# A change to a kernel

A Trainium2 kernel in raw Bass. Each change is traced through the code before it is run; then its result is given, and at the end why.

## The inputs

From the reference program:

~~~python
D_MODEL = 1024
BATCH = 1
SEQ = 512
DEPTH = 1
GRID_W = 64
CTX_LEN = 256
N_MIX_GROUPS = 4
D_GROUP = D_MODEL // N_MIX_GROUPS
D_MIX = N_MIX_GROUPS * D_GROUP
A_HEADS = 4
A_QK = 32
A_V = D_GROUP // A_HEADS
Q_BLOCK = 128
ROPE_BASE = 10000.0
B_HEADS = 4
B_DIM = D_GROUP // B_HEADS
WIN_R = 8
WIN_C = 16
POOL_SIZES = (2, 4, 8, 16)
POOL_CH = D_GROUP // len(POOL_SIZES)
HY_CH = D_GROUP
HY_ORDER = 2
HY_SHORT = 3
HY_BANDS = 16
HY_EMB = 1 + 2 * HY_BANDS
HY_HIDDEN = 64
HY_SIN_FREQ = 1.0
HY_MIN_DECAY = math.log(1e-2) / 1.5
HY_MAX_DECAY = math.log(1e-2) / 0.3
D_IN = 2 * A_HEADS * 2 * A_QK + A_HEADS * A_V + 3 * B_HEADS * B_DIM + D_GROUP + (HY_ORDER + 1) * HY_CH
N_EXPERTS = 16
N_EXPERT_GROUPS = 4
TOPK_GROUPS = 1
TOP_K = 2
D_EXPERT = 512
EPS = 1e-6
F32 = jnp.float32
ATTN_HEADS = 8
KV_HEADS = 2
Q_PER_KV = ATTN_HEADS // KV_HEADS
HEAD_DIM = 64
D_ATTN = ATTN_HEADS * HEAD_DIM
D_KV = KV_HEADS * HEAD_DIM
WINDOW = 128
BLOCK = 128
NUM_BUCKETS = 32
D_SSM = 512
def setup_inputs(seed=0):
    out = dict(first_inputs(seed))
    for name, value in second_inputs(seed + 1).items():
        if name != "x":
            out[name + "_2"] = value
    return out
def setup_inputs(seed=0):
    import zlib
    import numpy as np
    out = dict(_drawn_inputs(seed))
    spreads = {}
    factors = {'a_lambda': 8.0,
     'b_rpb': 8.0,
     'norm_gain_2': 8.0,
     'b_gate_2': 8.0,
     'attn_sink_2': 8.0,
     'rel_bias_table_2': 3.624,
     'ssm_a_re_2': 64.0,
     'ssm_a_im_2': 47.6,
     'ssm_log_dt_2': 49.744,
     'ssm_b_re_2': 64.0,
     'ssm_b_im_2': 64.0,
     'ssm_c_re_2': 64.0,
     'ssm_c_im_2': 64.0,
     'b_glu_2': 39.57}
    for name, (base, spread) in spreads.items():
        noise = np.random.default_rng([zlib.crc32(name.encode()), seed]).standard_normal(out[name].shape)
        drawn = base * np.exp(spread * noise) if base else spread * noise
        out[name] = jnp.asarray(drawn.astype(out[name].dtype))
    for name, factor in factors.items():
        out[name] = (out[name] * factor).astype(out[name].dtype)
    return out
~~~

## The kernel

This version passes the check below. Parts that the changes do not touch are left out, as marked.

~~~python
from contextlib import ExitStack
import math
import numpy as np
import concourse.bass as bass
from concourse import mybir
F32 = mybir.dt.float32
F32R = mybir.dt.float32r
ALU = mybir.AluOpType
ACT = mybir.ActivationFunctionType
AX_X = mybir.AxisListType.X
P = 128
D = 1024
KD = D // P
T = 512
C = 256
TC = T + C
# ... lines 17 to 19 left out
SLAB = 4096
RING = 3
# ... lines 22 to 41 left out
LIST = TILES_MAX + 1
# ... lines 43 to 63 left out
SLABS_FIRST = [(("ada", 0), 0), (("ada", 1), 1), (("ada", 2), 2), (("ada", 3), 0), (("w_in", 3), 1), (("w_in", 4), 2),
               (("ada", 4), 0), (("ada", 5), 0), (("ada", 6), 0), (("w_in", 0), 1), (("ada", 7), 0), (("w_in", 1), 2),
# ... lines 66 to 76 stand in the diff
    for i in range(n + 1):
# ... lines 78 to 91 left out
    kind = turn[0]
# ... lines 93 to 95 left out
        key = SECOND_CONV[turn[1]]
# ... lines 97 to 124 left out
        self.at, self.released = {}, {}
        self.order = [k for k, _ in units]
        self.by = dict(units)
        assert len(self.by) == len(units)
        count = {"act": 0, "dve": 0}
        for n, (key, engine) in enumerate(units):
# ... lines 131 to 141 left out
Q_SSM = 4
GP = 16
GQ = GP // Q_SSM
CH = 16
STEP = 8
# ... lines 147 to 153 left out
SSM_PARTS = {}
_at = 0
for _name, _n in (("Bb", 2 * 2 * GQ * CH), ("PB", 2 * 2 * GQ * STEP * CH), ("CA", 4 * GQ * (STEP + 1) * CH),
                  ("E", 2 * 2 * GQ * NCH), ("D", 2 * GQ * NCH)):
# ... lines 158 to 169 stand in the diff
        yield i, turn
# ... lines 171 to 175 left out
def units_after_moe():
# ... lines 177 to 179 left out
    u += [(("za", 0), "act"), (("za", 1), "act"), (("zs", 0), "act"), (("zs", 1), "act")]
# ... lines 181 to 201 stand in the diff
        twin = {}
        def sb(name, shape):
            start = nc.sbuf_base
            whole = ctx.enter_context(nc.sbuf_tensor(name, shape, F32))
# ... lines 206 to 208 left out
        def sem(name):
            return ctx.enter_context(nc.semaphore(name))
        PS = ctx.enter_context(nc.psum_tensor("PS", [P, 2 * PSLOTS, 512], F32))
        xT = sb("xT", [P, KD, T])
        hT = sb("hT", [P, KD, TC])
        ring = sb("ring", [P, RING, SLAB])
# ... lines 215 to 233 left out
        def region(start, shape):
            n = int(np.prod(shape))
            assert start + n <= arena.shape[1], (start, shape)
            names = "abcd"[:len(shape)]
            flat = arena[:, start:start + n]
            if len(shape) == 1:
                return flat
            return flat.rearrange(f"p ({' '.join(names)}) -> p {' '.join(names)}",
                                  **{c: s for c, s in zip(names, shape)})
# ... lines 243 to 341 left out
        at = [0]
        def after(*shape):
            r = region(at[0], list(shape))
            at[0] += int(np.prod(shape))
            return r
        u_T, u_perm = after(4, T), after(4, T)
        z_a, z_s = after(4, T), after(4, T)
        attn_at = at[0]
# ... lines 350 to 360 stand in the diff
            flat = ring[:, 0:2].rearrange("p a b -> p (a b)")[:, in_ring[0]:in_ring[0] + n]
# ... lines 362 to 366 left out
        ssm_PB.append(ringed(2, 2 * GQ, STEP * CH))
# ... lines 368 to 378 stand in the diff
        def rounded(x):
# ... lines 380 to 396 stand in the diff
        def R(name):
            a, b = ROW[name]
            return row[:, a:b]
        s_filled = sem("s_filled")
        s_act_read = sem("s_act_read")
        s_dve_read = sem("s_dve_read")
        s_slab = [sem(f"s_slab{j}") for j in range(RING)]
# ... lines 404 to 490 left out
        s_yback = sem("s_yback")
        s_yfull = sem("s_yfull")
        s_gelu = sem("s_gelu")
        s_ssm_out = sem("s_ssm_out")
        s_merged = sem("s_merged")
        s_x3 = sem("s_x3")
        s_final = sem("s_final")
        s_out = sem("s_out")
        s_uscr = sem("s_uscr")
        s_chunk = sem("s_chunk")
        s_w_hi = sem("s_w_hi")
        s_w_lo = sem("s_w_lo")
        s_h_hi, s_h_lo = sem("s_h_hi"), sem("s_h_lo")
        s_z_hi, s_z_lo = sem("s_z_hi"), sem("s_z_lo")
        s_u_hi, s_u_lo = sem("s_u_hi"), sem("s_u_lo")
        s_m_hi, s_m_lo = sem("s_m_hi"), sem("s_m_lo")
# ... lines 507 to 509 left out
        s_M = sem("s_M")
# ... lines 511 to 516 stand in the diff
            s = U.slot(key)
            return PS[:, 2 * s:2 * s + 2, :].rearrange("p a b -> p (a b)")
        def banks_free(eng, key):
            was = U.before(key)
            if was is not None:
                eng.wait_ge(s_act_read if U.by[was] == "act" else s_dve_read, U.released[was])
        def read(eng, key):
            eng.wait_ge(s_act_read if U.by[key] == "act" else s_dve_read, U.released[key])
        def filled(eng, key):
            eng.wait_ge(s_filled, U.full(key))
        def slab(key):
            return ring[:, SLOT_OF[slab_at[key]], :]
        def slab_here(eng, key):
            n = slab_at[key]
            uses = SLOT_OF[0:n + 1].count(SLOT_OF[n])
            eng.wait_ge(s_slab[SLOT_OF[n]], 16 * uses)
# ... lines 533 to 541 stand in the diff
            sp.dma_start(vec[:], vec_d).then_inc(s_small, 16)
# ... lines 543 to 549 left out
            def load(n):
                key = SLABS[n]
                slot = SLOT_OF[n]
# ... lines 553 to 559 stand in the diff
            for n in range(1, 3):
                load(n)
            sp.dma_start(fwd, tab_d["fwd"]).then_inc(s_fwd_in, 16)
            load(3)
            sp.dma_start(xT[:], xT_d).then_inc(s_x, 16)
            sp.dma_start(hT[:, :, T:TC], ctxT_d).then_inc(s_x, 16)
# ... lines 566 to 626 left out
            def load_w2(j):
                e = expert_of(j)
                sp.wait_ge(s_moe_lo[2], 2 * j)
                sp.dma_start(ring[:, 2], moe_d[bass.ds(3 * e + 2, 1)].rearrange("a p c -> p (a c)")).then_inc(s_moe_w[2], 16)
# ... lines 631 to 635 left out
            sp.wait_ge(s_moe_y, tiles)
# ... lines 637 to 642 stand in the diff
            for s in range(STEP):
                for b in range(4):
                    sp.dma_start(groups_of(s, b),
                                 u_scr.rearrange("(a b c) (s k) -> s b c a k", a=8, c=CH, k=NCH)[s, b]).then_inc(s_ug, 16)
            for h in range(GQA_HEADS):
                if h >= 2:
                    sp.wait_ge(s_gmax, QT * (h - 1))
# ... lines 650 to 655 stand in the diff
                    if q:
                        filled(sp, ("sy", q - 1))
                    for s in range(STEP):
# ... lines 659 to 667 stand in the diff
                    sp.dma_start(y_scr.rearrange("(a b c) (s k) -> s b c a k", a=8, c=CH, k=NCH)[s, b],
# ... lines 669 to 676 stand in the diff
            sp.wait_ge(s_out, 16 * KD)
        @block.gpsimd
        def _(pool):
# ... lines 680 to 717 left out
            W = T + 2 * POOL_PAD
# ... lines 719 to 778 left out
            def load_rotations(q):
                pool.dma_start(ssm_E.rearrange("p a b c -> p (a b c)"), prep_at(q, "E")).then_inc(s_ed, 16)
                pool.dma_start(ssm_D.rearrange("p a b -> p (a b)"), prep_at(q, "D")).then_inc(s_ed, 16)
            pool.wait_ge(s_out_pb, 32 * Q_SSM)
            pool.wait_ge(s_out_ca, 16 * Q_SSM)
            pool.wait_ge(s_out_ed, 32 * Q_SSM)
# ... lines 785 to 790 stand in the diff
# ... lines 791 to 793 left out
                if q + 1 < Q_SSM:
# ... lines 795 to 800 stand in the diff
            def then(ins):
                steps[0] += 1
                ins.then_inc(s_act, 1)
                act.wait_ge(s_act, steps[0])
            act.wait_ge(s_small, 64)
            act.wait_ge(s_const, 2)
            nc.scalar.activation(silu_c[:, :, 0], V("c"), ACT.Silu).then_inc(s_silu, 1)
            nc.scalar.activation(silu_c[:, :, 1], V("c_ctx"), ACT.Silu).then_inc(s_silu, 1)
# ... lines 809 to 1034 left out
            nc.scalar.activation(v_g.rearrange("p a b -> p (a b)"), bank(key, 1), ACT.Copy).then_inc(s_act_read, 1)
            for j in range(2):
                copy_unit(("u", j), u_T[:, 2 * j:2 * j + 2], two(("u", j)))
            for name, z in (("za", z_a), ("zs", z_s)):
                for j in range(2):
# ... lines 1040 to 1045 stand in the diff
                    copy_unit(key, ssm_W[:, j].rearrange("p a b -> p (a b)"), both(key))
                elif kind == "kern":
                    filled(act, key)
                    for g2 in range(2):
                        ins = nc.scalar.activation(
                            ssm_K[0:CH].rearrange("p (a b) c -> p a b c", b=2)[:, 2 * j:2 * j + 2, g2],
                            bank(key, g2)[0:CH, 0:2 * LAGS * CH].rearrange("p (a c) -> p a c", a=2), ACT.Copy)
                    ins.then_inc(s_act_read, 1)
                elif kind == "sv":
                    filled(act, key)
                    if q:
                        act.wait_ge(s_ssm_x, 4 * q)
                    for r in range(2):
                        src = bank(key, r).rearrange("p (a k) -> p a k", k=NCH)
                        nc.scalar.activation(ssm_V[:, r, 0:GQ], src[:, 0:GQ], ACT.Copy)
                        ins = nc.scalar.activation(ssm_V[:, r, GQ:, ::-1], src[:, GQ:], ACT.Copy)
                    ins.then_inc(s_act_read, 1)
                else:
                    filled(act, key)
                    for g2 in range(2):
                        for a_ in range(2):
                            dst = hT[:, 2 * q + a_, T:TC].rearrange("p (b g k) -> p b g k", b=2, g=2)[:, :, g2]
                            src = bank(key, g2)[:, 2 * NCH * a_:2 * NCH * a_ + 2 * NCH].rearrange("p (b k) -> p b k", b=2)
                            ins = nc.scalar.activation(dst, src, ACT.Copy)
                    ins.then_inc(s_act_read, 1)
# ... lines 1071 to 1077 stand in the diff
                cols = P * len(window(i % QT))
                if turn[0] == "s":
# ... lines 1080 to 1083 left out
                    nc.scalar.activation(stat[:, i % 8, 5:6], R("sink")[:, h:h + 1], ACT.Exp,
                                         bias=stat[:, i % 8, 0:1]).then_inc(s_sink, 1)
                    nc.scalar.activation(g_prob[:, i % 2, 0:cols], bank(key, 0)[:, 0:cols], ACT.Exp,
                                         bias=stat[:, i % 8, 0:1], accum_out=stat[:, i % 8, 1:2]).then_inc(s_act_read, 1)
                elif turn[0] == "t":
                    filled(act, key)
                    if i >= 1:
# ... lines 1091 to 1128 stand in the diff
                for c in range(2):
                    ins = nc.scalar.activation(glu_s[:, 2 * j + c], bank(key, c), ACT.Sigmoid,
                                               bias=V("b_glu", 2 * j + c, 2 * j + c + 1))
# ... lines 1132 to 1153 stand in the diff
            root(7, rstd[:, 0:T])
        @block.vector
        def _(dve):
            steps = [0]
            def then(ins):
                steps[0] += 1
                ins.then_inc(s_dve, 1)
                dve.wait_ge(s_dve, steps[0])
# ... lines 1162 to 1778 left out
            def states(i):
                q, r = i // ROUNDS, i % ROUNDS
                if q < Q_SSM:
                    if r == 5:
                        turn_back(q)
                    elif r == 6:
# ... lines 1785 to 1790 stand in the diff
                    g_norm(i)
                if i + 1 < n:
                    g_max(i + 1)
# ... lines 1794 to 1865 stand in the diff
                nc.vector.scalar_tensor_tensor(out=hT[:, k, 0:T], in0=xT[:, k], scalar=V("final_gain", k, k + 1),
                                               in1=rstd[:, 0:T], op0=ALU.mult, op1=ALU.mult).then_inc(s_final, 1)
        @block.tensor
        def _(pe):
            def start_unit(key):
                assert key == U.order[units_done[0]], (key, U.order[units_done[0]])
                units_done[0] += 1
                banks_free(pe, key)
            units_done = [0]
            def products(out, pairs, last=False):
                for n, (lhsT, rhs) in enumerate(pairs):
                    ins = nc.tensor.matmul(out, lhsT, rhs, start=(n == 0), stop=(n == len(pairs) - 1))
                if last:
                    ins.then_inc(s_filled, 1)
                return ins
# ... lines 1881 to 2274 left out
            features(("zs", 0), [(w, 2 * P), (w, 3 * P)])
# ... lines 2276 to 2282 stand in the diff
                key = ("wt", q, r)
# ... lines 2284 to 2286 left out
                ins.then_inc(s_filled, 1)
# ... lines 2288 to 2321 left out
            def ssm_sy(q):
# ... lines 2323 to 2325 left out
                pe.wait_ge(s_M, 16 * STEP * (q + 1))
                pe.wait_ge(s_ssm_x, 4 * q + 4)
                for g2 in range(2):
                    rows = slice(64 * g2, 64 * g2 + 64)
                    for gp in range(GQ):
                        g = 2 * (GQ * q + gp) + g2
                        ins = products(bank(key, g2)[:, NCH * gp:NCH * gp + NCH],
                                       [(ssm_M[:, 2 * gp + g2], U_g(g))]
# ... lines 2334 to 2340 stand in the diff
                h, nb = i // QT, i % QT
                rows = slice(64 * (h % 2), 64 * (h % 2) + 64)
# ... lines 2343 to 2348 left out
            for round_, turn in enumerate_rounds(n):
# ... lines 2350 to 2359 left out
                elif turn[0] == "t":
# ... lines 2361 to 2365 left out
                    ins.then_inc(s_filled, 1)
                else:
                    start_unit(key)
                    read(pe, ("g", "t", i))
                    rows = slice(64 * (h % 2), 64 * (h % 2) + 64)
# ... lines 2371 to 2416 stand in the diff
    inv_freq = 10000.0 ** (-np.arange(QKD // 4, dtype=np.float32) / np.float32(QKD // 4))
    ang = np.concatenate([(t // GRID_W).astype(np.float32)[:, None] * inv_freq,
# ... lines 2419 to 2450 left out
def k_major(w, cols):
# ... lines 2452 to 2458 stand in the diff
            out.append(k_major(a["w_in"][0][:, 512 * j:512 * j + 512], 512))
        elif name == "w_out":
            out.append(k_major(a["w_out"][0][:, 512 * j:512 * j + 512], 512))
        elif name == "in2":
            w = a["w_in_2"][0]
            order = np.r_[0:768, 1280:1792, 768:1280, 1792:2304]
# ... lines 2465 to 2472 stand in the diff
        elif name == "out2":
# ... lines 2474 to 2515 left out
    key = np.arange(GRID_W)
# ... lines 2517 to 2522 left out
def kernel(**inputs):
# ... lines 2524 to 2551 left out
    scratch = [nc.dram_tensor(n, (512, T), F32, kind="Internal").ap() for n in ("u_scratch", "y_scratch")]
    scratch.append(nc.dram_tensor("token_list", (P * LIST, 1), I32, kind="Internal").ap())
# ... lines 2554 to 2559 stand in the diff
    r = run(nc, [{f"in_{k}": v for k, v in arrays.items()}], core_ids=[0])
# ... lines 2561 to 2567 left out
~~~

## The check

Each version is built for the chip and then run in the instruction-level simulator with its race detector on. The run must end, and the outputs must be finite and agree with the reference within bounds. A version can fail by a data race, a semaphore race, a deadlock, NaN or inf, wrong values, a read of memory that it has not written, or a refusal by the build. The simulator fills memory that was never written with NaN and refuses most reads of bytes that still belong to an earlier tile.

## Change 1, to the kernel above

~~~diff
--- before.py
+++ after.py
@@ -66,11 +66,11 @@
                (("ada", 8), 0), (("ada", 9), 0), (("w_in", 2), 1), (("ada", 10), 0), (("ada", 11), 0),
                (("w_out", 0), 0), (("w_out", 1), 2)]
 SLABS = ([key for key, _ in SLABS_FIRST]
-         + [("in2", j) for j in range(5)]
-         + [("g", 0), ("mg", 0), ("g", 1), ("g", 2), ("mg", 1), ("g", 3), ("out2", 0), ("out2", 1)])
+         + [("in2", j) for j in range(5)] + [("mg", 0), ("mg", 1), ("out2", 0), ("out2", 1)])
+G_SLABS = [("g", j) for j in range(4)]
 N_BEFORE_MOE = 19
 N_BEFORE_OUT = 17
-SLOT_OF = [slot for _, slot in SLABS_FIRST] + [n % RING for n in range(N_BEFORE_MOE, len(SLABS))]
+SLOT_OF = [slot for _, slot in SLABS_FIRST] + [1, 2, 0, 1, 2] + [2, 0, 1, 2]
 SECOND_CONV = [("u_tr", 1)] + [("fwd", 1, f) for f in range(QT)] + [("inv", 1, c) for c in range(2)]
 def turns(a, n):
     yield from [("s", 0, c) for c in range(2 if a == "a" else 1)]
@@ -158,12 +158,14 @@
     SSM_PARTS[_name] = (_at, _at + _n)
     _at += _n
 NPREP = _at
+N_GATE = 2 * KD
+GATE_AT = {i: n for n, i in enumerate((3, 4, 5, 6, 7, 9, 13, 14, 15, 17, 21, 22, 23, 25, 28, 29))}
 def ssm_units(i):
     q, r = i // ROUNDS, i % ROUNDS
     out = [("sy", q - 1)] if r == 0 and q else []
     if q < Q_SSM:
         out += {0: [("wt", q, 0)], 1: [("wt", q, 1)], 2: [("kern", q, 0)], 3: [("kern", q, 1)], 4: [("sv", q)]}.get(r, [])
-    return out
+    return out + ([("gt", GATE_AT[i])] if i in GATE_AT else [])
 def enumerate_rounds(n):
     i = 0
     for turn in turns("g", n):
@@ -181,21 +183,15 @@
     n = GQA_HEADS * QT
     for i, turn in enumerate_rounds(n):
         u += [unit_of("g", turn)] if turn else [((kind, q, *j), "act") for kind, q, *j in ssm_units(i)]
-    u += [(("gate", 0), "act"), (("gate", 1), "act"), (("glu", 0), "act"), (("glu", 1), "act")]
-    for m in range(KD):
-        u += [(("branch", m), "dve")]
-        if m + 2 < KD:
-            u += [(("gate", m + 2), "act")]
+    u += [(("ba", j), "dve") for j in range(4)]
+    u += [(("glu", 0), "act"), (("glu", 1), "act")]
+    u += [(("bs", j), "dve") for j in range(4)]
     u += [(("o2", j), "dve") for j in range(4)]
     u += [(("n5",), "dve")]
     return u
-def split_units():
-    u = [("gate", 0), ("gate", 1)]
-    for m in range(KD):
-        u += [("branch", m)] + ([("gate", m + 2)] if m + 2 < KD else [])
-    return u + [("o2", j) for j in range(4)]
+LATE = [(name, j) for name in ("ba", "bs", "o2") for j in range(4)]
 def two_blocks(nc, xT_d, ctxT_d, slabs_d, vec_d, row_d, small_d, tab_d, bias_b_d, moe_d, g_bias_d, ssm_B_d,
-               ssm_C_d, u_scr, y_scr, token_list, stream_rows, y_rows, prep_scr, out_d):
+               ssm_C_d, u_scr, y_scr, token_list, stream_rows, y_rows, prep_scr, gate_scr, zs_scr, out_d):
     U = Units(units_of_block_one() + units_after_moe())
     slab_at = {k: n for n, k in enumerate(SLABS)}
     with ExitStack() as ctx:
@@ -350,11 +346,16 @@
         q_g, k_g, v_g = after(4, T), after(2, T), after(QT, P)
         g_bias, g_prob = after(2, WIN), after(2, WIN)
         ssm_Bb = after(2, 2 * GQ, CH)
+        ca_at = at[0]
         ssm_CA = [after(2, 2, GQ, (STEP + 1) * CH) for _ in range(2)]
+        pb_at = at[0]
         ssm_PB = [after(2, 2 * GQ, STEP * CH)]
         ssm_W = after(2, 2 * GQ, P)
         ssm_M = after(2 * GQ, P)
+        k_at = at[0]
         ssm_K = after(2 * GQ, LAGS * CH)
+        stage_at = k_at + 4 * T
+        gate_stage = region(stage_at, [2, T])
         in_ring = [0]
         def ringed(*shape):
             n = int(np.prod(shape))
@@ -368,11 +369,15 @@
         ssm_Bb = [ssm_Bb, ringed(2, 2 * GQ, CH)]
         g_probT = ringed(3, P)
         assert in_ring[0] <= 2 * SLAB
-        at[0] = attn_at
-        merged, gate_s, glu_s = after(KD, T), after(2, 2, T), after(4, T)
-        h_hi, merged_hi, w_hi = after(KD, T), after(KD, T), after(2, KD, P)
+        h_hi = region(0, [KD, T])
+        w_hi = z_s.rearrange("p a (b c) -> p (a b) c", c=P).rearrange("p (n k) c -> p n k c", n=2)
+        gate_s = region(pb_at, [KD, T])
+        w_glu = region(k_at, [4, T])
+        z_s2 = region(ca_at, [4, T])
+        u_back = glu_s = region(ca_at + 2 * 2 * GQ * (STEP + 1) * CH, [4, T])
+        z_hi = [region(stage_at + T * ((c + 2) % 4), [T]) for c in range(4)]
+        merged, merged_hi = hT[:, :, 0:T], region(attn_at, [KD, T])
         u_hi = u_perm
-        z_hi = [*(after(T) for _ in range(3)), glu_s[:, 0]]
         sq2 = region(0, [KD, T])
         def U_g(g):
             return hT[:, g // 4, T + NCH * (g % 4):T + NCH * (g % 4) + NCH]
@@ -380,17 +385,27 @@
             return bass.AP(twin[x.tensor.name], x.offset, x.ap)
         def as_float(x):
             return rounded(x).bitcast(F32)
-        def split_weights(key):
-            name, m = key
-            if name == "branch":
-                n = ("mg", m // 4)
-                w = slab(n).rearrange("p (b k c) -> p b k c", b=2, k=4)
-                return n, [w[:, c, :, P * (m % 4):P * (m % 4) + P] for c in range(2)]
-            n = ("g" if name == "gate" else "out2", m // 2)
-            w = slab(n).rearrange("p (k c) -> p k c", k=KD)
-            cols = [P * (m % 2), 256 + P * (m % 2)] if name == "gate" else [256 * (m % 2), 256 * (m % 2) + P]
-            return n, [w[:, :, c:c + P] for c in cols]
-        SPLIT = split_units()
+        def split_weights(n):
+            if n < N_GATE:
+                half = gate_half(n // 2).rearrange("p (k c) -> p k c", k=KD)
+                return half[:, :, P * (n % 2):P * (n % 2) + P]
+            n -= N_GATE
+            part, n = n // KD, n % KD
+            if part < 2:
+                w = slab(("mg", n // 4)).rearrange("p (b k c) -> p b k c", b=2, k=4)
+                return w[:, part, :, P * (n % 4):P * (n % 4) + P]
+            return slab(("out2", n // 4)).rearrange("p (k c) -> p k c", k=KD)[:, :, P * (n % 4):P * (n % 4) + P]
+        def gate_half(m):
+            at_ = 2048 * ((m + 1) % 2)
+            return ring[:, 2, at_:at_ + 2048]
+        N_SPLIT = N_GATE + 3 * KD
+        def chunk_done(eng, n):
+            if n < N_GATE:
+                filled(eng, ("gt", n))
+            elif n % 2:
+                filled(eng, LATE[(n - N_GATE) // 2])
+            else:
+                eng.wait_ge(s_chunk, (n - N_GATE) // 2 + 1)
         def V(name, lo=0, hi=None):
             a, b = VEC[name]
             return vec[:, a + lo:(b if hi is None else a + hi)]
@@ -511,6 +526,11 @@
         s_yscr = sem("s_yscr")
         s_moe_w = [sem(f"s_moe_w{j}") for j in range(3)]
         s_gbias = [sem(f"s_gbias{j}") for j in range(2)]
+        s_gw = [sem(f"s_gw{j}") for j in range(2)]
+        s_zs_out, s_zs_back, s_u_back = sem("s_zs_out"), sem("s_zs_back"), sem("s_u_back")
+        s_gate_out, s_gate_back = sem("s_gate_out"), sem("s_gate_back")
+        s_sig, s_ba = sem("s_sig"), sem("s_ba")
+        s_glu_in = sem("s_glu_in")
         def bank(key, half):
             return PS[:, 2 * U.slot(key) + half, :]
         def both(key):
@@ -533,9 +553,7 @@
         last_unit = {**{("ada", j): ("ada", j) for j in range(12)}, ("w_in", 3): ("hy", 0), ("w_in", 4): ("hy", 2), ("w_in", 0): ("ak_ctx",),
                      ("w_in", 1): ("bq",), ("w_in", 2): ("bv", 1), ("w_out", 0): ("wo", 1), ("w_out", 1): ("wo", 3),
                      ("in2", 0): ("q", 1), ("in2", 1): ("u", 0), ("in2", 2): ("za", 0), ("in2", 3): ("zs", 0),
-                     ("in2", 4): ("glu", 1), ("mg", 0): ("branch", 3), ("mg", 1): ("branch", 7),
-                     **{("g", j): ("gate", 2 * j + 1) for j in range(4)},
-                     ("out2", 0): ("o2", 1), ("out2", 1): ("o2", 3)}
+                     ("in2", 4): ("zs", 1)}
         block = ctx.enter_context(nc.Block())
         @block.sync
         def _(sp):
@@ -553,7 +571,18 @@
                 earlier = [m for m in range(n) if SLOT_OF[m] == slot]
                 if earlier and not N_BEFORE_OUT <= n < N_BEFORE_MOE + RING:
                     filled(sp, last_unit[SLABS[earlier[-1]]])
-                sp.dma_start(ring[:, slot, :], slabs_d[n]).then_inc(s_slab[slot], 16)
+                cols = slice(0, 2048) if key == ("in2", 4) else slice(0, SLAB)
+                sp.dma_start(ring[:, slot, cols], slabs_d[n, :, cols]).then_inc(s_slab[slot], 16)
+            def load_gate(m):
+                if m >= 2:
+                    filled(sp, ("gt", 2 * m - 3))
+                elif m == 1:
+                    filled(sp, ("zs", 1))
+                cols = slice(2048 * (m % 2), 2048 * (m % 2) + 2048)
+                sp.dma_start(gate_half(m), slabs_d[len(SLABS) + m // 2, :, cols]).then_inc(s_gw[m % 2], 16)
+            def load_late(key):
+                n = slab_at[key]
+                sp.dma_start(ring[:, SLOT_OF[n], :], slabs_d[n]).then_inc(s_slab[SLOT_OF[n]], 16)
             load(0)
             sp.dma_start(arena[:, R_HY:R_HY + 1024], row_d[:, ROW["f_b3"][0]:]).then_inc(s_decay_in, 16)
             sp.dma_start(decay, tab_d["decay"]).then_inc(s_decay_in, 16)
@@ -637,6 +666,7 @@
             sp.wait_ge(s_back[QT - 1], 16 * PICKS)
             for n in range(N_BEFORE_MOE, N_BEFORE_MOE + 5):
                 load(n)
+            load_gate(0)
             sp.wait_ge(s_uperm, 4)
             sp.dma_start(u_scr.rearrange("(q p) n -> p q n", p=P), u_perm).then_inc(s_uscr, 16)
             sp.wait_ge(s_uscr, 16)
@@ -650,6 +680,10 @@
                 else:
                     filled(sp, ("n4",))
                 sp.dma_start(g_bias[:, h % 2], g_bias_d[:, h]).then_inc(s_gbias[h % 2], 16)
+                if h == 0:
+                    load_gate(1)
+                elif h <= 6:
+                    load_gate(h + 1)
                 if h % 2:
                     q = h // 2
                     read(sp, ("kern", q, 1))
@@ -659,9 +693,13 @@
                         rows = slice(CH * s, CH * s + CH)
                         sp.dma_start(ssm_M[rows], ssm_K[0:CH, :, CH * (STEP - 1 - s):CH * (STEP - 1 - s) + P]
                                      ).then_inc(s_M, 16)
+            sp.wait_ge(s_M, 16 * STEP * Q_SSM)
+            sp.dma_start(w_glu, slabs_d[slab_at[("in2", 4)], :, 2048:SLAB].rearrange("p (k c) -> p k c", k=4)
+                         ).then_inc(s_glu_in, 16)
+            filled(sp, ("gt", N_GATE - 1))
+            load_late(("mg", 0))
             filled(sp, ("sy", Q_SSM - 1))
-            for n in range(N_BEFORE_MOE + 5, N_BEFORE_MOE + 7):
-                load(n)
+            load_late(("mg", 1))
             read(sp, ("sy", Q_SSM - 1))
             for s in range(STEP):
                 for b in range(4):
@@ -669,8 +707,9 @@
                                  groups_of(s, b)).then_inc(s_yscr, 16)
             sp.wait_ge(s_yscr, 16 * STEP * 4)
             sp.dma_start(u_perm, y_scr.rearrange("(q p) n -> p q n", p=P)).then_inc(s_yback, 16)
-            for n in range(N_BEFORE_MOE + 7, len(SLABS)):
-                load(n)
+            load_late(("out2", 0))
+            filled(sp, ("bs", 1))
+            load_late(("out2", 1))
             for k in range(KD):
                 sp.wait_ge(s_final, k + 1)
                 sp.dma_start(out_d[:, k], hT[:, k, 0:T]).then_inc(s_out, 16)
@@ -785,6 +824,8 @@
             load_operators(0)
             filled(pool, ("zs", 0))
             load_rotations(0)
+            read(pool, ("zs", 1))
+            pool.dma_start(zs_scr, z_s).then_inc(s_zs_out, 16)
             pool.wait_ge(s_prep, 48)
             load_operators(1)
             for q in range(1, Q_SSM):
@@ -795,6 +836,21 @@
                     filled(pool, ("sy", q - 1))
                     pool.wait_ge(s_prep, 48 * (q + 1))
                     load_operators(q + 1)
+            def gates_back(c, m):
+                pool.dma_start(gate_s[:, m:m + 4], gate_scr[:, c, m:m + 4]).then_inc(s_gate_back, 16)
+            filled(pool, ("sy", 2))
+            pool.wait_ge(s_zs_out, 16)
+            pool.dma_start(z_s2, zs_scr).then_inc(s_zs_back, 16)
+            filled(pool, ("sv", Q_SSM - 1))
+            pool.wait_ge(s_gate_out, 16 * N_GATE)
+            gates_back(0, 0)
+            gates_back(0, 4)
+            filled(pool, ("sy", Q_SSM - 1))
+            pool.dma_start(u_back, u_scr.rearrange("(q p) n -> p q n", p=P)).then_inc(s_u_back, 16)
+            for half in range(2):
+                pool.wait_ge(s_ba, 4 * half + 4)
+                pool.wait_ge(s_gate_back, 32 + 16 * half)
+                gates_back(1, 4 * half)
         @block.scalar
         def _(act):
             steps = [0]
@@ -1040,6 +1096,36 @@
                     filled(act, (name, j))
                     nc.scalar.activation(z[:, 2 * j:2 * j + 2], two((name, j)), ACT.Silu).then_inc(s_act_read, 1)
             n = GQA_HEADS * QT
+            def h_high(k):
+                act.wait_ge(s_uscr, 16)
+                nc.scalar.activation(rounded(h_hi[:, k]), hT[:, k, 0:T], ACT.Copy).then_inc(s_h_hi, 1)
+            def high(n):
+                if n < N_GATE:
+                    act.wait_ge(s_gw[n // 2 % 2], 16 * (n // 4 + 1))
+                    if n == 0:
+                        act.wait_ge(s_zs_out, 16)
+                else:
+                    part, c = (n - N_GATE) // KD, (n - N_GATE) % KD
+                    slab_here(act, ("out2" if part == 2 else "mg", c // 4))
+                if n >= 2:
+                    chunk_done(act, n - 2)
+                w = split_weights(n)
+                nc.scalar.activation(rounded(w_hi[:, n % 2, 0:w.shape[1]]), w, ACT.Copy).then_inc(s_w_hi, 1)
+            def gate_raw(n):
+                key, m, c = ("gt", n), n // 2, n % 2
+                filled(act, key)
+                if n >= 2:
+                    act.wait_ge(s_gate_out, 16 * (n - 1))
+                nc.scalar.activation(gate_stage[:, c], bank(key, 0), ACT.Identity,
+                                     bias=V("b_gate", KD * c + m, KD * c + m + 1)).then_inc(s_act_read, 1)
+            def gate_store(n):
+                read(act, ("gt", n))
+                act.dma_start(gate_scr[:, n % 2, n // 2], gate_stage[:, n % 2]).then_inc(s_gate_out, 16)
+            def z_high(c):
+                read(act, ("g", "o", 8 * c + 7))
+                if c >= 2:
+                    act.wait_ge(s_gate_out, 16 * N_GATE)
+                nc.scalar.activation(rounded(z_hi[c]), z_a[:, c], ACT.Copy).then_inc(s_z_hi, 1)
             def ssm_step(kind, q, j=None):
                 key = (kind, q) if j is None else (kind, q, j)
                 if kind == "wt":
@@ -1071,7 +1157,24 @@
             for round_, turn in enumerate_rounds(n):
                 if turn is None:
                     for unit in ssm_units(round_):
-                        ssm_step(*unit)
+                        if unit[0] != "gt":
+                            if unit == ("sy", Q_SSM - 1):
+                                high(N_GATE)
+                                high(N_GATE + 1)
+                                z_high(2)
+                                z_high(3)
+                            ssm_step(*unit)
+                    if round_ < 3:
+                        for k in ((0, 1, 2), (3, 4, 5), (6, 7))[round_]:
+                            h_high(k)
+                    if round_ == 2:
+                        high(0)
+                    if round_ in GATE_AT and GATE_AT[round_] + 1 < N_GATE:
+                        high(GATE_AT[round_] + 1)
+                    if round_ in GATE_AT:
+                        gate_raw(GATE_AT[round_])
+                    if round_ in (30, 31):
+                        z_high(round_ - 30)
                     continue
                 key, _ = unit_of("g", turn)
                 i = turn[1]
@@ -1091,38 +1194,20 @@
                         filled(act, ("g", "o", i - 1))
                     nc.scalar.activation(g_probT.rearrange("p a b -> p (a b)")[:, 0:cols], bank(key, 0)[:, 0:cols],
                                          ACT.Copy).then_inc(s_act_read, 1)
-            def gate(m):
-                key = ("gate", m)
-                filled(act, key)
-                if m >= 2:
-                    act.wait_ge(s_merged, m - 1)
-                for c in range(2):
-                    ins = nc.scalar.activation(gate_s[:, m % 2, c], bank(key, c), ACT.Sigmoid,
-                                               bias=V("b_gate", KD * c + m, KD * c + m + 1))
-                ins.then_inc(s_act_read, 1)
-            def high(n):
-                key, whole = split_weights(SPLIT[n])
-                slab_here(act, key)
-                for c, w in enumerate(whole):
-                    if n:
-                        if c == 0:
-                            act.wait_ge(s_chunk, n)
-                        else:
-                            filled(act, SPLIT[n - 1])
-                    nc.scalar.activation(rounded(w_hi[:, c, 0:w.shape[1]]), w, ACT.Copy).then_inc(s_w_hi, 1)
-            filled(act, ("sy", Q_SSM - 1))
-            for k in range(KD):
-                nc.scalar.activation(rounded(h_hi[:, k]), hT[:, k, 0:T], ACT.Copy).then_inc(s_h_hi, 1)
-            high(0)
-            high(1)
-            for c in range(3):
-                nc.scalar.activation(rounded(z_hi[c]), z_a[:, c], ACT.Copy).then_inc(s_z_hi, 1)
-            gate(0)
+                    if i in GATE_AT:
+                        gate_store(GATE_AT[i])
+            def sigmoids(c, m):
+                act.wait_ge(s_gate_back, 32 * c + 16 * (m // 4 + 1))
+                nc.scalar.activation(gate_s[:, m], gate_s[:, m], ACT.Sigmoid).then_inc(s_sig, 1)
+            for m in range(KD):
+                sigmoids(0, m)
+            for n in range(N_GATE + 2, N_GATE + 6):
+                high(n)
             for c in range(4):
                 act.wait_ge(s_yfull, c + 1)
                 nc.scalar.activation(u_T[:, c], u_T[:, c], ACT.Gelu_apprx_tanh).then_inc(s_gelu, 1)
-            high(2)
-            gate(1)
+            for n in range(N_GATE + 6, N_GATE + 10):
+                high(n)
             for j in range(2):
                 key = ("glu", j)
                 filled(act, key)
@@ -1132,22 +1217,21 @@
                 ins.then_inc(s_act_read, 1)
             for c in range(4):
                 act.wait_ge(s_ssm_out, c + 1)
-                if c == 0:
-                    nc.scalar.activation(rounded(z_hi[3]), z_a[:, 3], ACT.Copy).then_inc(s_z_hi, 1)
                 nc.scalar.activation(rounded(u_hi[:, c]), u_T[:, c], ACT.Copy).then_inc(s_u_hi, 1)
             def merged_high(m):
                 act.wait_ge(s_merged, m + 1)
                 nc.scalar.activation(rounded(merged_hi[:, m]), merged[:, m], ACT.Copy).then_inc(s_m_hi, 1)
-            for n in range(2, len(SPLIT)):
-                name, m = SPLIT[n]
-                if (name, m) == ("o2", 0):
-                    merged_high(KD - 1)
-                if n + 1 < len(SPLIT):
-                    high(n + 1)
-                if name == "gate":
-                    gate(m)
-                elif name == "branch" and m:
+            for m in range(KD):
+                sigmoids(1, m)
+            for m in range(KD):
+                high(N_GATE + 10 + m)
+                if m % 2 == 0 and m:
+                    merged_high(m - 2)
                     merged_high(m - 1)
+            merged_high(KD - 2)
+            merged_high(KD - 1)
+            for n in range(N_GATE + 10 + KD, N_SPLIT):
+                high(n)
             for k in range(KD):
                 act.wait_ge(s_x3, k + 1)
                 nc.scalar.activation(sq2[:, k], xT[:, k], ACT.Square).then_inc(s_sq, 1)
@@ -1785,6 +1869,16 @@
                         scans()
                     elif r == 7:
                         turn_forward(q)
+            def h_low(k):
+                dve.wait_ge(s_h_hi, k + 1)
+                nc.vector.tensor_tensor(rounded(hT[:, k, 0:T]), hT[:, k, 0:T], as_float(h_hi[:, k]), ALU.subtract).then_inc(s_h_lo, 1)
+            def low(n):
+                w = split_weights(n)
+                dve.wait_ge(s_w_hi, n + 1)
+                nc.vector.tensor_tensor(rounded(w), w, as_float(w_hi[:, n % 2, 0:w.shape[1]]), ALU.subtract).then_inc(s_w_lo, 1)
+            def z_low(c):
+                dve.wait_ge(s_z_hi, c + 1)
+                nc.vector.tensor_tensor(rounded(z_a[:, c]), z_a[:, c], as_float(z_hi[c]), ALU.subtract).then_inc(s_z_lo, 1)
             g_max(0)
             for i in range(n + 1):
                 if i < n:
@@ -1794,72 +1888,97 @@
                 if i >= 1:
                     g_out(i - 1)
                 states(i)
-            def low(n):
-                _, whole = split_weights(SPLIT[n])
-                for c, w in enumerate(whole):
-                    dve.wait_ge(s_w_hi, 2 * n + c + 1)
-                    nc.vector.tensor_tensor(rounded(w), w, as_float(w_hi[:, c, 0:w.shape[1]]), ALU.subtract).then_inc(s_w_lo, 1)
-            for k in range(KD):
-                dve.wait_ge(s_h_hi, k + 1)
-                nc.vector.tensor_tensor(rounded(hT[:, k, 0:T]), hT[:, k, 0:T], as_float(h_hi[:, k]), ALU.subtract).then_inc(s_h_lo, 1)
-            low(0)
-            low(1)
-            def z_low(c):
-                dve.wait_ge(s_z_hi, c + 1)
-                nc.vector.tensor_tensor(rounded(z_a[:, c]), z_a[:, c], as_float(z_hi[c]), ALU.subtract).then_inc(s_z_lo, 1)
-            for c in range(3):
+                if i < 3:
+                    for k in ((0, 1, 2), (3, 4, 5), (6, 7))[i]:
+                        h_low(k)
+                if i == 2:
+                    low(0)
+                if i in GATE_AT and GATE_AT[i] + 1 < N_GATE:
+                    low(GATE_AT[i] + 1)
+            for c in range(2):
                 z_low(c)
+            for n in range(2):
+                low(N_GATE + n)
+            z_low(2)
+            z_low(3)
+            def branch_a(j):
+                key = ("ba", j)
+                filled(dve, key)
+                for c in range(2):
+                    m = 2 * j + c
+                    dve.wait_ge(s_sig, m + 1)
+                    ins = nc.vector.tensor_tensor(merged[:, m], gate_s[:, m], bank(key, c), ALU.mult)
+                    if c:
+                        ins.then_inc(s_dve_read, 1)
+                        read(dve, key)
+                        dve.sem_inc(s_ba, 1)
+                    else:
+                        ins.then_inc(s_ba, 1)
+            for j in range(2):
+                low(N_GATE + 2 * j + 2)
+                low(N_GATE + 2 * j + 3)
+                branch_a(j)
+            dve.wait_ge(s_yback, 16)
+            dve.wait_ge(s_u_back, 16)
             for c in range(4):
-                if c == 0:
-                    dve.wait_ge(s_yback, 16)
                 nc.vector.scalar_tensor_tensor(out=u_T[:, c].rearrange("p (k s) -> p k s", s=STEP),
-                                               in0=u_T[:, c].rearrange("p (k s) -> p k s", s=STEP),
+                                               in0=u_back[:, c].rearrange("p (s k) -> p k s", s=STEP),
                                                scalar=V("ssm_d", c, c + 1),
                                                in1=u_perm[:, c].rearrange("p (s k) -> p k s", s=STEP),
                                                op0=ALU.mult, op1=ALU.add).then_inc(s_yfull, 1)
+            for j in range(2, 4):
+                low(N_GATE + 2 * j + 2)
+                low(N_GATE + 2 * j + 3)
+                branch_a(j)
+            dve.wait_ge(s_zs_back, 16)
             for c in range(4):
                 dve.wait_ge(s_gelu, c + 1)
-                then(nc.vector.tensor_tensor(z_s[:, c], z_s[:, c], u_T[:, c], ALU.mult))
-            low(2)
+                then(nc.vector.tensor_tensor(z_s2[:, c], z_s2[:, c], u_T[:, c], ALU.mult))
             filled(dve, ("glu", 1))
             for c in range(4):
                 read(dve, ("glu", c // 2))
-                nc.vector.tensor_tensor(u_T[:, c], z_s[:, c], glu_s[:, c], ALU.mult).then_inc(s_ssm_out, 1)
-            z_low(3)
+                nc.vector.tensor_tensor(u_T[:, c], z_s2[:, c], glu_s[:, c], ALU.mult).then_inc(s_ssm_out, 1)
             for c in range(4):
                 dve.wait_ge(s_u_hi, c + 1)
                 nc.vector.tensor_tensor(rounded(u_T[:, c]), u_T[:, c], as_float(u_hi[:, c]), ALU.subtract).then_inc(s_u_lo, 1)
             def merged_low(m):
                 dve.wait_ge(s_m_hi, m + 1)
                 nc.vector.tensor_tensor(rounded(merged[:, m]), merged[:, m], as_float(merged_hi[:, m]), ALU.subtract).then_inc(s_m_lo, 1)
-            for n in range(2, len(SPLIT)):
-                name, m = key = SPLIT[n]
-                if key == ("o2", 0):
-                    merged_low(KD - 1)
-                if n + 1 < len(SPLIT):
-                    low(n + 1)
-                if name == "branch":
-                    read(dve, ("gate", m))
-                    filled(dve, key)
-                    then(nc.vector.tensor_tensor(gate_s[:, m % 2, 0], gate_s[:, m % 2, 0], bank(key, 0), ALU.mult))
-                    nc.vector.tensor_tensor(gate_s[:, m % 2, 1], gate_s[:, m % 2, 1], bank(key, 1),
-                                            ALU.mult).then_inc(s_dve_read, 1)
-                    read(dve, key)
-                    nc.vector.tensor_tensor(merged[:, m], gate_s[:, m % 2, 0], gate_s[:, m % 2, 1],
-                                            ALU.add).then_inc(s_merged, 1)
-                    if m:
-                        merged_low(m - 1)
-                elif name == "o2":
-                    filled(dve, key)
-                    for c in range(2):
-                        k = 2 * m + c
-                        ins = nc.vector.tensor_tensor(xT[:, k], bank(key, c), xT[:, k], ALU.add)
-                        if c:
-                            ins.then_inc(s_dve_read, 1)
-                            read(dve, key)
-                            dve.sem_inc(s_x3, 1)
-                        else:
-                            ins.then_inc(s_x3, 1)
+            for j in range(4):
+                key = ("bs", j)
+                low(N_GATE + KD + 2 * j + 2)
+                low(N_GATE + KD + 2 * j + 3)
+                filled(dve, key)
+                for c in range(2):
+                    m = 2 * j + c
+                    dve.wait_ge(s_sig, KD + m + 1)
+                    ins = nc.vector.tensor_tensor(gate_s[:, m], gate_s[:, m], bank(key, c), ALU.mult)
+                    if c:
+                        ins.then_inc(s_dve_read, 1)
+                        read(dve, key)
+                    else:
+                        then(ins)
+                    nc.vector.tensor_tensor(merged[:, m], merged[:, m], gate_s[:, m], ALU.add).then_inc(s_merged, 1)
+                if j:
+                    merged_low(2 * j - 2)
+                    merged_low(2 * j - 1)
+            merged_low(KD - 2)
+            merged_low(KD - 1)
+            for j in range(4):
+                key = ("o2", j)
+                if j < 3:
+                    low(N_GATE + 2 * KD + 2 * j + 2)
+                    low(N_GATE + 2 * KD + 2 * j + 3)
+                filled(dve, key)
+                for c in range(2):
+                    k = 2 * j + c
+                    ins = nc.vector.tensor_tensor(xT[:, k], bank(key, c), xT[:, k], ALU.add)
+                    if c:
+                        ins.then_inc(s_dve_read, 1)
+                        read(dve, key)
+                        dve.sem_inc(s_x3, 1)
+                    else:
+                        ins.then_inc(s_x3, 1)
             norm(("n5",), T)
             inverse(7, rstd[:, 0:T])
             for k in range(KD):
@@ -2276,7 +2395,6 @@
             slab_here(pe, ("in2", 4))
             w = slab(("in2", 4))[:, 0:2048].rearrange("p (k c) -> p k c", k=KD)
             features(("zs", 1), [(w, 0), (w, P)])
-            w_glu = slab(("in2", 4))[:, 2048:4096].rearrange("p (k c) -> p k c", k=4)
             def ssm_wt(q, r):
                 if r == 0:
                     pe.wait_ge(s_prep, 48 * (q + 1))
@@ -2334,7 +2452,22 @@
                                        + [(CA[rows, r, d, gp, CH * (1 - d):CH * (1 - d) + P], ssm_X[rows, r, GQ * d + gp])
                                           for d in range(2) for r in range(2)])
                 ins.then_inc(s_filled, 1)
-            ssm = dict(wt=ssm_wt, kern=ssm_kern, sv=ssm_sv, sy=ssm_sy)
+            def three_passes(out, n, w, hi, lo):
+                pe.wait_ge(s_w_lo, n + 1)
+                pairs = []
+                for k in range(w.shape[1]):
+                    w_h, w_l = rounded(w_hi[:, n % 2, k]), rounded(w[:, k])
+                    x_h, x_l = rounded(hi[k]), rounded(lo[:, k])
+                    pairs += [(w_h, x_h), (w_h, x_l), (w_l, x_h)]
+                return products(out, pairs)
+            def gate(n):
+                key = ("gt", n)
+                start_unit(key)
+                if n == 0:
+                    pe.wait_ge(s_h_lo, KD)
+                three_passes(bank(key, 0), n, split_weights(n), [h_hi[:, k] for k in range(KD)], hT[:, :, 0:T]
+                             ).then_inc(s_filled, 1)
+            ssm = dict(wt=ssm_wt, kern=ssm_kern, sv=ssm_sv, sy=ssm_sy, gt=gate)
             n = GQA_HEADS * QT
             def g_scores(i):
                 key = ("g", "s", i)
@@ -2371,46 +2504,36 @@
                     kv = h // 4
                     products(bank(key, 0)[rows, 0:P],
                              [(v_g[:, t, 64 * kv:64 * kv + 64], g_probT[:, j]) for j, t in enumerate(w)], last=True)
-            def split_unit(n):
-                name, m = key = SPLIT[n]
+            def late(name, j):
+                key = (name, j)
                 start_unit(key)
-                _, whole = split_weights(key)
-                if key == ("gate", 0):
-                    pe.wait_ge(s_h_lo, KD)
-                elif key == ("branch", 0):
-                    pe.wait_ge(s_z_lo, 4)
-                elif key == ("o2", 0):
-                    pe.wait_ge(s_m_lo, KD)
-                for c, w in enumerate(whole):
-                    if name == "gate":
-                        hi, lo = h_hi, hT[:, :, 0:T]
-                    elif name == "o2":
-                        hi, lo = merged_hi, merged
+                if j == 0:
+                    if name == "ba":
+                        pe.wait_ge(s_z_lo, 4)
+                    elif name == "bs":
+                        pe.wait_ge(s_u_lo, 4)
                     else:
-                        hi, lo = (None, z_a) if c == 0 else (u_hi, u_T)
-                    if key == ("branch", 0) and c == 1:
-                        pe.wait_ge(s_u_lo, 4)
-                    pe.wait_ge(s_w_lo, 2 * n + c + 1)
-                    pairs = []
-                    for k in range(w.shape[1]):
-                        w_h, w_l = rounded(w_hi[:, c, k]), rounded(w[:, k])
-                        x_h, x_l = rounded(z_hi[k] if hi is None else hi[:, k]), rounded(lo[:, k])
-                        pairs += [(w_h, x_h), (w_h, x_l), (w_l, x_h)]
-                    ins = products(bank(key, c), pairs, last=(c == 1))
-                    if c == 0:
-                        ins.then_inc(s_chunk, 1)
-            split_unit(0)
-            split_unit(1)
+                        pe.wait_ge(s_m_lo, KD)
+                hi, lo = {"ba": (z_hi, z_a), "bs": ([u_hi[:, k] for k in range(4)], u_T),
+                          "o2": ([merged_hi[:, k] for k in range(KD)], merged)}[name]
+                for c in range(2):
+                    n = N_GATE + 2 * LATE.index(key) + c
+                    three_passes(bank(key, c), n, split_weights(n), hi, lo).then_inc(s_filled if c else s_chunk, 1)
+            for j in range(4):
+                late("ba", j)
             for j in range(2):
                 key = ("glu", j)
                 start_unit(key)
                 if j == 0:
+                    pe.wait_ge(s_glu_in, 16)
                     pe.wait_ge(s_gelu, 4)
                 for c in range(2):
                     at = 256 * j + P * c
                     products(bank(key, c), [(w_glu[:, k, at:at + P], u_T[:, k]) for k in range(4)], last=(c == 1))
-            for n in range(2, len(SPLIT)):
-                split_unit(n)
+            for j in range(4):
+                late("bs", j)
+            for j in range(4):
+                late("o2", j)
             square_sums(("n5",), sq2, 5 * KD)
 def shape_tables():
     t = np.arange(T)
@@ -2452,7 +2575,7 @@
     return w.reshape(-1, P, cols).transpose(1, 0, 2).reshape(P, -1)
 def slabs_of(a):
     out = []
-    for name, j in SLABS:
+    for name, j in SLABS + G_SLABS:
         if name == "ada":
             out.append(k_major(a["ada_w"][0][:, 512 * j:512 * j + 512], 512))
         elif name == "w_in":
@@ -2465,8 +2588,8 @@
             w = k_major(w[:, order[512 * j:512 * j + 512]], min(512, 2304 - 512 * j - 512 + 512))
             out.append(w if j < 4 else np.concatenate([w, k_major(a["w_glu_2"][0], 512)], axis=1))
         elif name == "g":
-            w = a["w_in_2"][0][:, 2304:].reshape(D, 2, 4, 256)[:, :, j].reshape(D, 512)
-            out.append(k_major(w, 512))
+            w = a["w_in_2"][0][:, 2304:].reshape(D, 2, KD, P)
+            out.append(np.concatenate([k_major(w[:, :, m].reshape(D, 256), 256) for m in (2 * j, 2 * j + 1)], axis=1))
         elif name == "mg":
             out.append(np.concatenate([k_major(a[n][0][:, 512 * j:512 * j + 512], 512)
                                        for n in ("w_branch_attn_2", "w_branch_ssm_2")], axis=1))
@@ -2554,6 +2677,8 @@
     scratch += [nc.dram_tensor(n, (r, D), F32, kind="Internal").ap()
                 for n, r in (("stream_rows", T), ("y_rows", P * TILES_MAX))]
     scratch.append(nc.dram_tensor("ssm_scratch", (Q_SSM * P, NPREP), F32, kind="Internal").ap())
+    scratch.append(nc.dram_tensor("gate_scratch", (P, 2, KD, T), F32, kind="Internal").ap())
+    scratch.append(nc.dram_tensor("zs_scratch", (P, 4, T), F32, kind="Internal").ap())
     two_blocks(nc, ap["xT"], ap["ctxT"], ap["slabs"], ap["vec"], ap["row"],
                     {k: ap[f"small_{k}"] for k in small}, {k: ap[f"tab_{k}"] for k in tab}, ap["bias_b"],
                     ap["moe"], ap["g_bias"], ap["ssm_B"], ap["ssm_C"], *scratch, out)
~~~

### Trace

**1. The hunks, in order.**
- `SLABS`/`G_SLABS`/`SLOT_OF`: gate weights leave the slab list. mg and out2 take slots 2, 0, 1, 2.
- `GATE_AT`, `ssm_units`: 16 `gt` units enter attention rounds 3 to 29.
- `units_after_moe`, `LATE`: `ba`, `glu`, `bs`, `o2` units.
- Buffers: `h_hi`, `w_hi`, `gate_s`, `w_glu`, `z_s2`, `u_back`, `z_hi`, `gate_stage`, `merged`, `merged_hi` overlay other regions.
- `split_weights`, `gate_half`, `chunk_done`: one chunk of 128 columns at a time.
- New semaphores, among them `s_gw[2]`, `s_gate_out`, `s_gate_back`, `s_sig`, `s_ba`.
- SP: half-slab loads, `load_gate`, `load_late`, `w_glu`.
- Pool: z_s out and back, `gates_back`, `u_back`.
- ACT: `h_high`, `high`, `gate_raw`, `gate_store`, `z_high`, `sigmoids`.
- DVE and PE: matching lows, branches and `three_passes`.
- Host: repacked g slabs and two DRAM scratches.

**2. Slab counts.** `SLABS_FIRST` has 19 entries, so there are 19+5+4 = 28 slabs, and `SLOT_OF` also has 28. The in2 slots 1, 2, 0, 1, 2 equal 19%3 to 23%3. mg 0 (slot 2) follows `filled(sp, ("gt", N_GATE - 1))`. mg 1 (slot 0) and out2 0 (slot 1) follow `filled(sp, ("sy", Q_SSM - 1))`. out2 1 overwrites mg 0 after `filled(sp, ("bs", 1))`. mg 0 serves chunks 0 to 3 of both branches, whose last unit is bs 1. Slots are sound.

**3. Can a gate half be overwritten early?** Half 0 is `ring[:, 2, 2048:4096]`, which the trimmed in2 4 load leaves free. Half 1 is 0:2048 and waits for `("zs", 1)`. m=2 waits for gt 1, and m=7 waits for gt 11, the last chunk of m=5. `s_gw[m % 2]` serves one load in flight: for n=6, m=3 and the wait is 16*(6//4+1) = 32, the second load on that parity. This closes.

**4. Does SP stall attention?** Head h issues its bias first, then gate h+1, which waits for gt 2h-1. At h=3 that is gt 5 (round 9); the M copies for q=1 are needed at round 16. At h=6 it is gt 11 (round 22), and the head 7 bias is needed for `g_max(28)` in round 27. The chain advances.

**5. Region sums in floats.** `attn_at` = 8192. With WIN 384, `ca_at` is 13568. Each CA is 2*2*4*9*16 = 2304, so `pb_at` is 18176 and `k_at` is 18176+2048+2048+1024 = 23296. `stage_at` is 25344 and z_hi ends at 27392. The old late layout reached 28160, so the arena holds it. `gate_s` (4096) covers exactly PB[0] and W. `z_s2` and `u_back` (2048 each) fit within the two CAs.

**6. Lifetimes of the overlays.** `h_hi` covers `u_T` and `u_perm`. `h_high` waits `s_uscr` 16, reached after SP saw `s_uperm` 4 and the store landed. `u_back` restores u in permuted order, and the new `in0` view uses `(s k)`, so values agree. `w_hi` lies in `z_s`; `high(0)` waits `s_zs_out` 16, and Pool stored after `read(pool, ("zs", 1))`. `z_s2` follows sy 2, the last user of CA[0]; `u_back` follows sy 3. `glu_s` is written only after `s_gelu` 4, hence after the reads of `u_back`. `w_glu` overwrites K after all 16*8*4 of `s_M`. `merged` over hT starts after ba 0, which follows every gate product. No stale byte appears.

**7. `w_hi` and chunk waits.** `high(n)` waits for n-2. `high(21)` waits for chunk 19, which is `filled` of `LATE[1]` = ba 1, and DVE gives low 18 and 19 in its first trip. `high(22)` waits `s_chunk` >= (20-16)//2+1 = 3. The last, n=39, waits for chunk 37, o2 2. Nothing circular is found here.

**8. Where does `gate_store` stand?** It sits in the `t` branch and waits for `read(act, ("gt", n))`. If the None turn of a round came after its `t` turn, ACT would wait on itself. The yield of None is in the lines left out; the pairing of raw in the None turn and store in `t` only makes sense with None first. This is not counted as a fault.

**9. Which increments meet the waits on `s_gate_out`?** Every store uses one semaphore: `.then_inc(s_gate_out, 16)`. `gate_raw(0)` and `gate_raw(1)` wait for nothing there, and `gate_store(1)` waits only for the ACT read of gt 1. So stores 0 and 1 (rounds 3 and 4) may both be in flight. In round 5, `gate_raw(2)` waits `16 * (n - 1)` = 16, meaning store 0 has landed, before overwriting `gate_stage[:, 0]`. The Trainium skill, in "DMA: Bandwidth & Descriptors", says a DMA's 16 increments come from engines that finish independently, and that two DMAs in flight on one semaphore can fill each other's count. It also says completion is not FIFO per issuing engine. So 9 increments of store 0 and 7 of store 1 pass the wait. In a middle trip, `gate_raw(8)` waits 112 with stores 6 and 7 both possibly outstanding: `gate_raw(7)` had asked only for 96. Nothing orders store n-1 behind store n-2.

**10. Same question on `s_gate_back`.** `gates_back(0, 0)` and `gates_back(0, 4)` are issued back to back. `sigmoids(0, 0)` waits `32 * c + 16 * (m // 4 + 1)` = 16, meant for the first alone. Increments of the second can meet it, and ACT could read unlanded bytes of `gate_s`. The later pair is serialised: `pool.wait_ge(s_gate_back, 32 + 16 * half)` gives 32 and then 48 before each issue. That guard is missing for the first pair.

**11. Remaining places.** `s_ba` rises once per m, with the odd one after `read(dve, key)`, so 4 and 8 are exact. `z_high(3)` waits for o 31, which needs only PE and DVE. It stands before ACT's `sy` copy, while PE's sy 3 needs nothing from that ACT step. The host packing of g places m=2j and 2j+1 as two halves of 2048, matching `gate_half` with 256 columns per k.

**12. Weighing.** Values, space and liveness hold on the printed lines, with the None order unseen. The first fault met is the wait of 16 in `gate_raw(2)`, which increments of two DMAs can satisfy; the wait of 16 in `sigmoids(0, m)` repeats it. The overwrite of `gate_stage` is its data consequence, but the ambiguous wait itself comes first. The forecast is a semaphore race; the main doubt is whether the detector treats DMAs of one queue as completing in order.

Verdict before the run: it fails with a semaphore race (chance of passing: 23 in 100).

### Result

The version failed with a semaphore race.

~~~text
SemaphoreRace: Activation (I-1479) waits for semaphore $242 s_gate_out >= 16, which can be met by Activation (I-1450) (incremented it to 16) and also by Activation (I-1469) (incremented it to 32): on hardware the wait may pass after either.
~~~

## Trying a fix

Step 9 found this fault. The message's wait is `gate_raw(2)`: store 0 takes `s_gate_out` to 16 and store 1 to 32, and nothing orders store 1 after either. A repair needs one semaphore per half of `gate_stage`; step 10's pair on `s_gate_back` needs a wait between its two loads.

~~~diff
--- before.py
+++ after.py
@@ -529,5 +529,6 @@
         s_gw = [sem(f"s_gw{j}") for j in range(2)]
         s_zs_out, s_zs_back, s_u_back = sem("s_zs_out"), sem("s_zs_back"), sem("s_u_back")
-        s_gate_out, s_gate_back = sem("s_gate_out"), sem("s_gate_back")
+        s_gate_out = [sem(f"s_gate_out{j}") for j in range(2)]
+        s_gate_back = sem("s_gate_back")
         s_sig, s_ba = sem("s_sig"), sem("s_ba")
         s_glu_in = sem("s_glu_in")
@@ -843,6 +844,8 @@
             pool.dma_start(z_s2, zs_scr).then_inc(s_zs_back, 16)
             filled(pool, ("sv", Q_SSM - 1))
-            pool.wait_ge(s_gate_out, 16 * N_GATE)
+            for j in range(2):
+                pool.wait_ge(s_gate_out[j], 8 * N_GATE)
             gates_back(0, 0)
+            pool.wait_ge(s_gate_back, 16)
             gates_back(0, 4)
             filled(pool, ("sy", Q_SSM - 1))
@@ -1116,14 +1119,15 @@
                 filled(act, key)
                 if n >= 2:
-                    act.wait_ge(s_gate_out, 16 * (n - 1))
+                    act.wait_ge(s_gate_out[n % 2], 16 * (n // 2))
                 nc.scalar.activation(gate_stage[:, c], bank(key, 0), ACT.Identity,
                                      bias=V("b_gate", KD * c + m, KD * c + m + 1)).then_inc(s_act_read, 1)
             def gate_store(n):
                 read(act, ("gt", n))
-                act.dma_start(gate_scr[:, n % 2, n // 2], gate_stage[:, n % 2]).then_inc(s_gate_out, 16)
+                act.dma_start(gate_scr[:, n % 2, n // 2], gate_stage[:, n % 2]).then_inc(s_gate_out[n % 2], 16)
             def z_high(c):
                 read(act, ("g", "o", 8 * c + 7))
                 if c >= 2:
-                    act.wait_ge(s_gate_out, 16 * N_GATE)
+                    for j in range(2):
+                        act.wait_ge(s_gate_out[j], 8 * N_GATE)
                 nc.scalar.activation(rounded(z_hi[c]), z_a[:, c], ACT.Copy).then_inc(s_z_hi, 1)
             def ssm_step(kind, q, j=None):
~~~

Store n comes after `gate_raw(n)`, which waits for store n-2 on the same parity, so each semaphore has one store in flight. Eight stores per parity give the final 128. The loads on `s_gate_back` now run one after another, and the new Pool wait depends only on a DMA already issued. One more semaphore is taken; s_gate_out is already number 242, so the total of 256 is near. A hidden data race in the many overlays is the larger risk. Chance of passing: 66 in 100.

The patched version passed the check.

The run confirms that one semaphore per half of `gate_stage` and a Pool wait between the first two loads satisfy the check; the patched version was not run on a chip. The stores keep their order and can still overlap in pairs. A semaphore per half is not the only repair: a wait before each store for the store before it would also close this race, at the cost of that overlap. The first pair of loads into `gate_s` loses its overlap, which one semaphore per half would have kept. No run tested the `s_gate_back` hunk alone. The extra semaphore fitted.

## Why change 1 failed

When the increments that a wait counts come from DMAs, as here, an increment that it does not count is safe only when it is ordered after that wait or after the increments that the wait counted. The reason is on the Trainium skill's page "DMA: Bandwidth & Descriptors": a transfer's increments come from engines that finish independently, so a wait meant for one of two transfers in flight needs a semaphore that the other does not raise, a count that takes the total of both, or an order of the younger after the older or after the wait. Before the change the gates went from the banks through the sigmoid straight into `gate_s`, with no DMA to count.

By that page a chip could be harmed: nine increments of store 0 plus seven of store 1 pass the wait, and the staging half may be overwritten while store 0 still reads it, leaving wrong gates in `gate_scr`. Not run.

The trace in hindsight. The forecast was right, and by the real cause, which step 9 names. Its recounts hold: `gate_raw(7)` waits for 96 and `gate_raw(8)` for 112.

Step 10's second fault is real by the same rule, though the message stops before it. The patched version removes it: the second load is issued only after the first has raised `s_gate_back` to 16, and the later pair keeps its waits for 32 and 48.

Step 11 is false in "o 31, which needs only PE and DVE": PE runs `read(pe, ("g", "t", i))`, so it also needs ACT's copy of t 31.

Step 5 rests on an unprinted WIN, step 6 partly on left-out CA users, step 8 on the unseen None order. The doubt about the detector is settled for this wait: it does not take the increments of these two stores of one queue on one semaphore as ordered.

To carry over. When a change lets several DMAs, loads or stores, raise one semaphore, list for each wait the transfers that can be in flight before it passes; if two can be, a threshold meant for the older one alone does not identify it, even when one engine issues both. A wait for the total of both, or an order of the younger after the older or after the wait, is safe.
